# Re-anchoring the late split of the kept first-mixer operands on the vector engine, and reordering the matmuls of two interleaved output-projection quads

A Trainium2 kernel in Tile, reviewed for correctness before it was run.

## The reference

~~~python
import jax, jax.numpy as jnp
from jax import lax
import numpy as np
D_MODEL = 1024
BATCH = 1
SEQ = 1024
DEPTH = 2
GRID_W = 64
CTX_LEN = 256
W_CONV = D_MODEL
W_LRU = D_MODEL
W_EVEN = W_CONV + W_LRU
N_LRU_HEADS = 8
LRU_HEAD_DIM = W_LRU // N_LRU_HEADS
CONV_WIDTH = 31
CONV_PAD = (15, 15)
SHORT_CONV_WIDTH = 4
SHORT_CONV_PAD = (2, 1)
LRU_C = 8.0
W_POOL = 2 * D_MODEL
POOL_WINDOWS = (2, 4, 8, 16)
N_POOL_GROUPS = len(POOL_WINDOWS)
POOL_GROUP_DIM = W_POOL // N_POOL_GROUPS
N_EVEN = (DEPTH + 1) // 2
N_ODD = DEPTH // 2
RMS_EPS = 1e-6
LN_EPS = 1e-5
kernel_name = "hybrid_conv_rglru_pool_prefix_dit"
def rmsnorm(x, g):
    xf = x.astype(jnp.float32)
    y = xf * lax.rsqrt(jnp.mean(xf * xf, axis=-1, keepdims=True) + RMS_EPS)
    return (y * g.astype(jnp.float32)).astype(x.dtype)
def layernorm(x, g, b):
    xf = x.astype(jnp.float32)
    mu = jnp.mean(xf, axis=-1, keepdims=True)
    var = jnp.mean(jnp.square(xf - mu), axis=-1, keepdims=True)
    y = (xf - mu) * lax.rsqrt(var + LN_EPS) * g.astype(jnp.float32) + b.astype(jnp.float32)
    return y.astype(x.dtype)
def modulate(h, shift, scale):
    return h * (1 + scale) + shift
def depthwise_conv(u, w, b, pad):
    y = lax.conv_general_dilated(
        u, w[:, None, :].astype(u.dtype), window_strides=(1,), padding=(pad,),
        dimension_numbers=("NWC", "WIO", "NWC"), feature_group_count=u.shape[-1])
    return y + b.astype(u.dtype)
def conformer_conv(va, vg, p):
    u = va * jax.nn.sigmoid(vg)
    u = depthwise_conv(u, p["conv_w"], p["conv_b"], CONV_PAD)
    return jax.nn.silu(layernorm(u, p["ln_g"], p["ln_b"]))
def lru_coeffs(u2, p):
    bn, n = u2.shape[0], u2.shape[1]
    uf = u2.astype(jnp.float32)
    uh = uf.reshape(bn, n, 2, N_LRU_HEADS, LRU_HEAD_DIM)
    gr = jnp.einsum("bnkhi,khij->bnkhj", uh, p["w_r"].astype(jnp.float32)).reshape(bn, n, 2, W_LRU)
    gi = jnp.einsum("bnkhi,khij->bnkhj", uh, p["w_i"].astype(jnp.float32)).reshape(bn, n, 2, W_LRU)
    r = jax.nn.sigmoid(gr + p["b_r"].astype(jnp.float32))
    i = jax.nn.sigmoid(gi + p["b_i"].astype(jnp.float32))
    log_a = -LRU_C * r * jax.nn.softplus(-p["lam"].astype(jnp.float32))
    a = jnp.exp(log_a)
    bx = jnp.sqrt(-jnp.expm1(2.0 * log_a)) * (i * uf)
    return a, bx
def lru_scan(a, bx, h0, with_outputs):
    def step(h, ab):
        at, bt = ab
        h = at * h + bt
        return h, (h if with_outputs else None)
    hT, hs = lax.scan(step, h0, (jnp.swapaxes(a, 0, 1), jnp.swapaxes(bx, 0, 1)))
    return hT, hs
def rglru_branch(xb, p, h0, with_outputs):
    u = depthwise_conv(xb, p["sconv_w"], p["sconv_b"], SHORT_CONV_PAD)
    u2 = jnp.stack([u, u[:, ::-1]], axis=2)
    a, bx = lru_coeffs(u2, p)
    hT, hs = lru_scan(a, bx, h0, with_outputs)
    if not with_outputs:
        return None, hT
    y = hs[:, :, 0] + hs[::-1, :, 1]
    return jnp.swapaxes(y, 0, 1).astype(xb.dtype), hT
def even_mixer(h, h0, p):
    z = h @ p["w_in"]
    va, vg, ga, xb, gb = jnp.split(
        z, [W_CONV, 2 * W_CONV, 3 * W_CONV, 3 * W_CONV + W_LRU], axis=-1)
    y_a = conformer_conv(va, vg, p) * jax.nn.silu(ga)
    y_b, hT = rglru_branch(xb, p, h0, True)
    y_b = y_b * jax.nn.silu(gb)
    return jnp.concatenate([y_a, y_b], axis=-1) @ p["w_out"], hT
def multiscale_pool(u):
    n = u.shape[1]
    uf = u.astype(jnp.float32)
    s = jnp.pad(jnp.cumsum(uf, axis=1), ((0, 0), (1, 0), (0, 0)))
    t = jnp.arange(n)
    parts = []
    for g, w in enumerate(POOL_WINDOWS):
        lo = jnp.clip(t - w // 2, 0, n)
        hi = jnp.clip(t + w // 2, 0, n)
        sg = s[:, :, g * POOL_GROUP_DIM:(g + 1) * POOL_GROUP_DIM]
        cnt = (hi - lo).astype(jnp.float32)[None, :, None]
        parts.append((sg[:, hi] - sg[:, lo]) / cnt)
    return (jnp.concatenate(parts, axis=-1) - uf).astype(u.dtype)
def odd_mixer(h, p, on_grid):
    bn, n = h.shape[0], h.shape[1]
    z = h @ p["w_in"]
    u, g = jnp.split(z, [W_POOL], axis=-1)
    if on_grid:
        rows = n // GRID_W
        d = multiscale_pool(u.reshape(bn * rows, GRID_W, W_POOL)).reshape(bn, n, W_POOL)
    else:
        d = multiscale_pool(u)
    d = d.reshape(bn, n, N_POOL_GROUPS, POOL_GROUP_DIM)
    y = jnp.einsum("bngi,gij->bngj", d, p["w_grp"]).reshape(bn, n, W_POOL) * p["scale"]
    return (y * jax.nn.silu(g)) @ p["w_out"]
def setup_inputs(seed: int = 0) -> dict:
    key = jax.random.key(seed)
    ks = jax.random.split(key, 32)
    f32 = jnp.float32
    def nrm(k, shape, s):
        return s * jax.random.normal(k, shape, f32)
    ua = jax.random.uniform(ks[20], (N_EVEN, 2, W_LRU), f32, 0.9, 0.999)
    pa = ua ** (1.0 / LRU_C)
    lam = jnp.log(pa) - jnp.log1p(-pa)
    return {
        "x": nrm(ks[0], (BATCH, SEQ, D_MODEL), 1.0),
        "c": nrm(ks[1], (BATCH, D_MODEL), 1.0),
        "ctx": nrm(ks[2], (BATCH, CTX_LEN, D_MODEL), 1.0),
        "c_ctx": nrm(ks[3], (D_MODEL,), 1.0),
        "norm_g": 1.0 + nrm(ks[4], (DEPTH, D_MODEL), 0.1),
        "mod_w": nrm(ks[5], (DEPTH, D_MODEL, 3 * D_MODEL), 0.5 * D_MODEL ** -0.5),
        "mod_b": nrm(ks[6], (DEPTH, 3 * D_MODEL), 0.02),
        "ev_w_in": nrm(ks[7], (N_EVEN, D_MODEL, 3 * W_CONV + 2 * W_LRU), D_MODEL ** -0.5),
        "ev_conv_w": nrm(ks[8], (N_EVEN, CONV_WIDTH, W_CONV), CONV_WIDTH ** -0.5),
        "ev_conv_b": nrm(ks[9], (N_EVEN, W_CONV), 0.02),
        "ev_ln_g": 1.0 + nrm(ks[10], (N_EVEN, W_CONV), 0.1),
        "ev_ln_b": nrm(ks[11], (N_EVEN, W_CONV), 0.02),
        "ev_sconv_w": nrm(ks[12], (N_EVEN, SHORT_CONV_WIDTH, W_LRU), SHORT_CONV_WIDTH ** -0.5),
        "ev_sconv_b": nrm(ks[13], (N_EVEN, W_LRU), 0.02),
        "ev_w_r": nrm(ks[14], (N_EVEN, 2, N_LRU_HEADS, LRU_HEAD_DIM, LRU_HEAD_DIM), LRU_HEAD_DIM ** -0.5),
        "ev_b_r": nrm(ks[15], (N_EVEN, 2, W_LRU), 0.02),
        "ev_w_i": nrm(ks[16], (N_EVEN, 2, N_LRU_HEADS, LRU_HEAD_DIM, LRU_HEAD_DIM), LRU_HEAD_DIM ** -0.5),
        "ev_b_i": nrm(ks[17], (N_EVEN, 2, W_LRU), 0.02),
        "ev_lam": lam,
        "ev_w_out": nrm(ks[18], (N_EVEN, W_EVEN, D_MODEL), W_EVEN ** -0.5),
        "od_w_in": nrm(ks[21], (N_ODD, D_MODEL, 2 * W_POOL), D_MODEL ** -0.5),
        "od_w_grp": nrm(ks[22], (N_ODD, N_POOL_GROUPS, POOL_GROUP_DIM, POOL_GROUP_DIM), POOL_GROUP_DIM ** -0.5),
        "od_scale": 1.0 + nrm(ks[23], (N_ODD, W_POOL), 0.1),
        "od_w_out": nrm(ks[24], (N_ODD, W_POOL, D_MODEL), W_POOL ** -0.5),
        "final_g": 1.0 + nrm(ks[25], (D_MODEL,), 0.1),
    }
def reference(x, c, ctx, c_ctx, norm_g, mod_w, mod_b,
              ev_w_in, ev_conv_w, ev_conv_b, ev_ln_g, ev_ln_b, ev_sconv_w, ev_sconv_b,
              ev_w_r, ev_b_r, ev_w_i, ev_b_i, ev_lam, ev_w_out,
              od_w_in, od_w_grp, od_scale, od_w_out, final_g):
    bn = x.shape[0]
    sc = jax.nn.silu(c)
    scc = jax.nn.silu(c_ctx)
    for l in range(DEPTH):
        ctx_out_needed = any(j % 2 == 0 for j in range(l + 1, DEPTH))
        shift, scale, gate = jnp.split(sc @ mod_w[l] + mod_b[l], 3, axis=-1)
        hx = modulate(rmsnorm(x, norm_g[l]), shift[:, None], scale[:, None])
        if ctx_out_needed or l % 2 == 0:
            shift_c, scale_c, gate_c = jnp.split(scc @ mod_w[l] + mod_b[l], 3, axis=-1)
            hc = modulate(rmsnorm(ctx, norm_g[l]), shift_c, scale_c)
        j = l // 2
        if l % 2 == 0:
            pe = {"w_in": ev_w_in[j], "conv_w": ev_conv_w[j], "conv_b": ev_conv_b[j],
                  "ln_g": ev_ln_g[j], "ln_b": ev_ln_b[j], "sconv_w": ev_sconv_w[j],
                  "sconv_b": ev_sconv_b[j], "w_r": ev_w_r[j], "b_r": ev_b_r[j],
                  "w_i": ev_w_i[j], "b_i": ev_b_i[j], "lam": ev_lam[j], "w_out": ev_w_out[j]}
            h0 = jnp.zeros((bn, 2, W_LRU), jnp.float32)
            if ctx_out_needed:
                out_c, h_ctx = even_mixer(hc, h0, pe)
            else:
                xb_c = hc @ pe["w_in"][:, 3 * W_CONV:3 * W_CONV + W_LRU]
                _, h_ctx = rglru_branch(xb_c, pe, h0, False)
            out_x, _ = even_mixer(hx, h_ctx, pe)
        else:
            po = {"w_in": od_w_in[j], "w_grp": od_w_grp[j], "scale": od_scale[j], "w_out": od_w_out[j]}
            if ctx_out_needed:
                out_c = odd_mixer(hc, po, False)
            out_x = odd_mixer(hx, po, True)
        x = x + gate[:, None] * out_x
        if ctx_out_needed:
            ctx = ctx + gate_c * out_c
    return rmsnorm(x, final_g)
_drawn_inputs = setup_inputs
def setup_inputs(seed=0):
    import zlib
    import numpy as np
    out = dict(_drawn_inputs(seed))
    spreads = {}
    factors = {'ctx': 9.584,
     'ev_conv_b': 8.0,
     'ev_ln_g': 6.256,
     'ev_ln_b': 32.485,
     'ev_b_r': 51.438,
     'ev_b_i': 25.016,
     'od_scale': 3.492}
    for name, (base, spread) in spreads.items():
        noise = np.random.default_rng([zlib.crc32(name.encode()), seed]).standard_normal(out[name].shape)
        drawn = base * np.exp(spread * noise) if base else spread * noise
        out[name] = __import__('jax').numpy.asarray(drawn.astype(out[name].dtype))
    for name, factor in factors.items():
        out[name] = (out[name] * factor).astype(out[name].dtype)
    return out
~~~

## The kernel before

This version passed the check below.

Parts that the change does not touch are left out, as marked.

~~~python
from contextlib import ExitStack, nullcontext
import numpy as np
import concourse.bass as bass
import concourse.tile as tile
from concourse import mybir
from concourse._compat import with_exitstack
F32 = mybir.dt.float32
F32R = mybir.dt.float32r
AF = mybir.ActivationFunctionType
ALU = mybir.AluOpType
PSUM = bass.MemoryType.PSUM
P = 128
S = 1024
C = 256
E = C + S
D = 1024
KT = D // P
H = 512
HALF = (slice(0, H), slice(H, S))
ROW = 64
GROUPS = (1, 3, 2, 0)
WINDOWS = tuple(2 << g for g in GROUPS)
PADW = 8
PW = ROW + 2 * PADW
NR = H // ROW
O_CONVW = 0
O_CONVB = O_CONVW + KT * 31
O_LNG = O_CONVB + KT
O_L4 = O_LNG + KT
O_SCW = O_L4 + KT
O_SCB = O_SCW + KT * 4
O_BR = O_SCB + KT
O_BI = O_BR + 2 * KT
O_LAM = O_BI + 2 * KT
O_NG = O_LAM + 2 * KT
O_MB = O_NG + 2 * KT
O_OS = O_MB + 2 * 3 * KT
O_FG = O_OS + 2 * KT
N_SM = O_FG + KT
BOPS = ("b11", "t1", "t2", "b21", "t3", "b22", "t4")
@with_exitstack
def body(ctx, tc, xT, ctxT, cc, ccol, modT, modW, win, gw, wout, wu, grp, wg, wo1, small, edge, ident, outT):
    nc = tc.nc
    mult, add, sub = ALU.mult, ALU.add, ALU.subtract
    base = ctx.enter_context(tc.tile_pool(name="base", bufs=1))
    dpool = ctx.enter_context(tc.tile_pool(name="dpool", bufs=16))
    xpool = ctx.enter_context(tc.tile_pool(name="xpool", bufs=KT))
    wpool = ctx.enter_context(tc.tile_pool(name="wpool", bufs=2))
    tpool = ctx.enter_context(tc.tile_pool(name="tpool", bufs=4))
    apool = ctx.enter_context(tc.tile_pool(name="apool", bufs=2))
    pm = ctx.enter_context(tc.tile_pool(name="pm", bufs=4, space=PSUM))
    pc = ctx.enter_context(tc.tile_pool(name="pc", bufs=1, space=PSUM))
    dram = ctx.enter_context(tc.tile_pool(name="dram", bufs=1, space=bass.MemoryType.DRAM))
    wfold = [dram.tile([4, P, KT, P], F32, tag=f"wfold{g}", name=f"wfold{g}") for g in range(4)]
    yb_raw = [dram.tile([P, S], F32, tag=f"yb_raw{j}", name=f"yb_raw{j}") for j in range(KT)]
    y_raw = [{n: dram.tile([P, 2 * S], F32, tag=f"y_{n}_{p}", name=f"y_{n}_{p}") for n in BOPS} for p in range(2)]
    x1_part = [dram.tile([P, S], F32, tag=f"x1_part{j}", name=f"x1_part{j}") for j in range(KT)]
    def dtile(name, dt=F32):
        return dpool.tile([P, S], dt, tag="d", name=name)
    def xtile(name, dt=F32):
        return xpool.tile([P, S], dt, tag="x", name=name)
    def ttile(name):
        return tpool.tile([P, H], F32, tag="t", name=name)
    def atile(name):
        return apool.tile([P, NR * PW], F32, tag="acc", name=name)
    def psum(name):
        return pm.tile([P, H], F32, tag="mm", name=name)
    def wide(name):
        return pc.tile([P, S], F32, tag="xb", name=name)
    def banks(name, n):
# ... lines 71 to 73 left out
        return [pc.tile([P, H], F32, tag=f"c{i}", name=f"{name}_{i}") for i in range(2)]
# ... lines 75 to 83 left out
    class Written:
        def __init__(self, eng):
            self.eng, self.last = eng, None
        def __getattr__(self, name):
            def run(*args, **kw):
                with ExitStack() as octx:
                    if self.last is not None:
                        octx.enter_context(tc.issue_after(self.last.ins))
                    self.last = getattr(self.eng, name)(*args, **kw)
                return self.last
            return run
    chain, chained = [None], [True]
    def load(out, src):
# ... lines 97 to 110 left out
    def wload(src, name, eng, n=D, out=None):
        raw = wpool.tile([P, n], F32, tag="wr", name=f"wr_{name}")
        load(raw, src)
        if out is None:
            hi = wpool.tile([P, n], F32R, tag="wh", name=f"wh_{name}")
            lo = wpool.tile([P, n], F32R, tag="wl", name=f"wl_{name}")
# ... lines 117 to 132 left out
    sm = base.tile([P, N_SM], F32, name="sm")
    eg = base.tile([P, 4 * 16], F32, name="eg")
    def col(o, n=1):
        return sm[:, o : o + n]
    ones = base.tile([P, P], F32, name="ones")
    nc.vector.memset(ones, 1.0 / D)
    ones_r = base.tile([P, P], F32R, name="ones_r")
    nc.vector.tensor_copy(out=ones_r, in_=ones)
    eps_r = base.tile([P, 1], F32, name="eps_r")
    nc.vector.memset(eps_r, 1e-6)
    eps_l = base.tile([P, 1], F32, name="eps_l")
    nc.vector.memset(eps_l, 1e-5)
    tiny = base.tile([P, 1], F32, name="tiny")
    nc.vector.memset(tiny, 1e-34)
    NL = 2 * KT
    lam = col(O_LAM, NL)
    chalf = base.tile([P, NL], F32, name="chalf")
    cneg = base.tile([P, NL], F32, name="cneg")
    sa = base.tile([P, NL], F32, name="sa")
    sb = base.tile([P, NL], F32, name="sb")
    sz = base.tile([P, NL], F32, name="sz")
# ... lines 154 to 187 left out
    m0 = base.tile([P, 2, 3 * KT], F32, name="m0")
    a0 = base.tile([P, 2, KT], F32, name="a0")
    m1 = base.tile([P, 1, 3 * KT], F32, name="m1")
    a1 = base.tile([P, 1, KT], F32, name="a1")
# ... lines 192 to 230 left out
    EVAC = 1000
    ctpool = tc.alloc_tile_pool(name="ctpool", bufs=4)
    cpool = tc.alloc_tile_pool(name="cpool", bufs=1)
    def ctile(name, dt):
        return ctpool.tile([P, D], dt, tag="ct", name=name)
    cL = cpool.tile([P, D], F32, name="cL")
    with ExitStack() as sctx:
        fpool = sctx.enter_context(tc.tile_pool(name="fpool", bufs=5))
        gpool = sctx.enter_context(tc.tile_pool(name="gpool", bufs=7))
        spool = sctx.enter_context(tc.tile_pool(name="spool", bufs=1))
        A, V = Written(nc.scalar), Written(nc.vector)
        acc = [atile("ssq0"), atile("ssq1")]
        accc = spool.tile([P, C], F32, name="ssqc")
        ccv = spool.tile([P, KT, 2], F32, name="ccv")
        cpad = spool.tile([P, KT, 32], F32, name="cpad")
        V.memset(cpad, 0.0)
        sel = tpool.tile([P, H], F32R, tag="t", name="sel")
# ... lines 248 to 253 left out
        def g_load(n, part=slice(0, D)):
            if n not in gs:
                raws["g", n] = dtile(f"graw_{n}")
                gs[n] = [gpool.tile([P, D], F32R, tag="g", name=f"{v}_{n}") for v in ("gh", "gl")]
            load(raws["g", n][:, part], grp[n // 2, n % 2][:, part])
        def w_load(n, src=None):
            raws[n] = wpool.tile([P, D], F32, tag="wr", name=f"wr_{n}")
            load(raws[n], wu[n // 4, n % 4] if src is None else src)
        def w_tiles(n):
            if n not in ws:
                ws[n] = [wpool.tile([P, D], F32R, tag=v, name=f"{v}_{n}") for v in ("wh", "wl")]
# ... lines 265 to 284 left out
        def fold_copy(n, s):
            if s == 0:
                outs[n] = fpool.tile([P, S], F32, tag="fo", name=f"fo_{n}").rearrange("p (m s c) -> p m s c", s=2, c=P)
# ... lines 288 to 319 left out
        def mod_cols(b):
# ... lines 321 to 324 left out
            for j in range(2):
                ms = slice(j * KT + k0, j * KT + k0 + n)
                V.tensor_tensor(out=m0[:, :, ms], in0=t[:, n * j : n * (j + 1), 0:2].rearrange("p m c -> p c m"),
                                in1=col(O_MB + ms.start, n).unsqueeze(1).to_broadcast([P, 2, n]), op=add)
            V.scalar_tensor_tensor(out=a0[:, :, k0 : k0 + n], in0=m0[:, :, KT + k0 : KT + k0 + n], scalar=1.0,
                                   in1=col(O_NG + k0, n).unsqueeze(1).to_broadcast([P, 2, n]), op0=add, op1=mult)
        hh, hl = [None] * KT, [None] * KT
# ... lines 332 to 335 left out
        def x_high(k, part=slice(0, D)):
            if hh[k] is None:
                hh[k], hl[k] = dtile(f"h0h_{k}", F32R), dtile(f"h0l_{k}", F32R)
            A.activation(hh[k][:, part], xs[k][:, part], AF.Identity, bias=m0[:, 0, k : k + 1])
        def x_low(k, part=slice(0, D)):
            V.scalar_tensor_tensor(out=hl[k][:, part], in0=xs[k][:, part], scalar=m0[:, 0, k : k + 1],
                                   in1=hh[k][:, part].bitcast(F32), op0=add, op1=sub)
        g_load(0)
# ... lines 344 to 421 left out
        parts = tpool.tile([P, 2, 2 * P], F32R, tag="t", name="hl_x")
# ... lines 423 to 550 left out
    def ctx_split():
        for i in range(2):
            th, tl = ctile(f"cth{i}", F32R), ctile(f"ctl{i}", F32R)
            for k in range(4):
                cs = slice(k * C, (k + 1) * C)
                vec(nc.vector.tensor_scalar, out=cx[i][:, cs], in0=cx[i][:, cs], scalar1=a0[:, 1, 4 * i + k : 4 * i + k + 1],
                    scalar2=m0[:, 1, 4 * i + k : 4 * i + k + 1], op0=mult, op1=add)
                ch.append(th[:, cs])
                cl.append(tl[:, cs])
# ... lines 560 to 564 left out
    def gate_dot(m, raw):
        vec(nc.vector.scalar_tensor_tensor, out=raw, in0=raw, scalar=1.0, in1=cL,
            op0=mult, op1=mult, accum_out=m0[:, 0, m : m + 1])
    def on(eng, f, *args, **kw):
        with ExitStack() as octx:
# ... lines 570 to 591 left out
    def raw_load(src, name):
        raw = wpool.tile([P, D], F32, tag="wr", name=f"wr_{name}")
        nc.sync.dma_start(raw, src)
        return raw
    def raw_split(raw, name):
        hi = wpool.tile([P, D], F32R, tag="wh", name=f"wh_{name}")
        lo = wpool.tile([P, D], F32R, tag="wl", name=f"wl_{name}")
# ... lines 599 to 602 left out
    NT = 15
    wsum = base.tile([P, KT, NT], F32, name="wsum")
    taps = col(O_CONVW, KT * 31).rearrange("p (j k) -> p j k", k=31)
    nc.vector.tensor_tensor(out=wsum, in0=taps[:, :, 0 : 2 * NT : 2], in1=taps[:, :, 1 : 2 * NT : 2], op=add)
    edges = base.tile([P, KT], F32, name="edges")
    edge_junk = base.tile([P, 8], F32, name="edge_junk")
# ... lines 609 to 659 left out
    NSPREAD = 5
# ... lines 661 to 693 left out
    with ExitStack() as actx:
        upool = actx.enter_context(tc.tile_pool(name="upool", bufs=4, reuse_waits="tile"))
        lpool = actx.enter_context(tc.tile_pool(name="lpool", bufs=1))
        L = [lpool.tile([P, E], F32, tag=f"l{i}", name=f"l{i}") for i in range(6)]
        def utile(name, dt=F32):
            return upool.tile([P, E], dt, tag="u", name=name)
# ... lines 700 to 761 left out
        for j in range(KT):
# ... lines 763 to 769 left out
            if state is None:
                ctx_split()
                decay_exp()
                wva = [wpool.tile([P, D], F32R, tag=v, name=f"{v}_va0") for v in ("wh", "wl")]
# ... lines 774 to 798 left out
            gwh, gwl = [tpool.tile([P, H], F32R, tag="t", name=f"w{n}_gw{j}") for n in "hl"]
            raw = wpool.tile([P, H], F32, tag="wr", name=f"wr_gw{j}")
# ... lines 801 to 826 left out
            if state is None:
                for m in range(3 * KT - 2, 3 * KT):
                    gate_dot(m, gate_raw[m - 2 * KT])
                vec(nc.vector.tensor_tensor, out=m0[:, 0, 2 * KT :], in0=m0[:, 0, 2 * KT :],
                    in1=col(O_MB + 2 * KT, KT), op=add)
                decay_rates()
# ... lines 833 to 903 left out
        hi = wpool.tile([P, D], F32R, tag="wh", name="wh_gb4")
        lo = wpool.tile([P, D], F32R, tag="wl", name="wl_gb4")
# ... lines 906 to 913 left out
    vpool = ctx.enter_context(tc.tile_pool(name="vpool", bufs=2, reuse_waits="tile"))
    d2pool = ctx.enter_context(tc.tile_pool(name="d2pool", bufs=16, reuse_waits="tile"))
    def d2tile(name, dt=F32):
        return d2pool.tile([P, S], dt, tag="d2", name=name)
    hpool = ctx.enter_context(tc.tile_pool(name="hpool", bufs=1))
    m1p = hpool.tile([P, 2 * KT, 2], F32, name="m1p")
    cH = hpool.tile([P, H], F32, tag="cH", name="cH")
    def vtile(name):
        return vpool.tile([P, H], F32, tag="v", name=name)
    KH = KT // 2
# ... lines 924 to 931 left out
    def block_sums(b11, b12, b21, b22, t3, eng, whole=True):
# ... lines 933 to 935 left out
        if whole:
            eng.tensor_tensor(out=b21, in0=b21, in1=b11, op=sub)
        return dict(t2=b11, t1=b12, t3=t3, t4=b21, b21=b21, b22=b22)
    loaded, parted, subbed = [None], [], [None]
    def wquad(*args, mid=None, **kw):
        ops = {}
# ... lines 942 to 945 left out
    def wquad_steps(ops, src, name, ring, late=False, hold=None):
        raw = []
        for i in range(2):
            r = wpool.tile([P, D], F32, tag="wr", name=f"wr_{name}_{i}")
# ... lines 950 to 953 left out
        def op(v, i):
            t = ring(f"wq_{name}_{i}")
            with tc.issue_after(hold.ins) if hold else nullcontext():
                parted[:] = split(v, t[:, HALF[0]], t[:, HALF[1]], nc.vector)
            return t
        ops[1] = op(a11, 1)
# ... lines 960 to 988 left out
    def quad(w, name, ops, put, ahead=None, tied=False, mid=None, pend=None):
# ... lines 990 to 1000 left out
        if pend is None:
            prod(c, p5, ops["t1"], True, False)
        else:
            pend[0](c, p5, ops["t1"], True, False)
            pend[1]()
        with tc.high_priority(offset=EVAC):
# ... lines 1007 to 1033 left out
    def wr_tile(name):
        return wpool.tile([P, D], F32, tag="wr", name=name)
# ... lines 1036 to 1068 left out
    def wob_evict(m, h):
        v = ttile(f"wo_{m}_{h}")
        act(v, wob_ps[m][h], AF.Identity, scale=m0[:, 0, 2 * KT + m : 2 * KT + m + 1])
        t = vtile(f"xp{m}_{h}")
        nc.sync.dma_start(t, xT[m][:, HALF[h]])
# ... lines 1074 to 1076 left out
    def mean_parts(acc_, name):
        hi, lo = [tpool.tile([P, H], F32R, tag="t", name=f"{n}_{name}") for n in ("mh", "ml")]
# ... lines 1079 to 1162 left out
    for h in range(2):
        ga_silu(0, h)
        ln_scale(h)
        for j in (0, KH, 1, KH + 1, 2, KH + 2, 3, KH + 3):
            ln_silu(j, h)
        ga_evict(0, h)
    for h in range(2):
        ga_silu(KH, h)
        ga_evict(KH, h)
    fixed[0] = False
    def mod_halves():
        for q in range(2):
            load_c(0, cH, HALF[q])
            for k in range(KT):
                for n in (k, KT + k):
                    raw = ttile(f"mod1_{n}_{q}")
                    nc.sync.dma_start(raw, modT[1, n, :, HALF[q]])
                    nc.vector.scalar_tensor_tensor(out=raw, in0=raw, scalar=1.0, in1=cH, op0=mult, op1=mult,
                                                   accum_out=m1p[:, n, q : q + 1])
                    if q:
                        nc.vector.scalar_tensor_tensor(out=m1[:, 0, n : n + 1], in0=m1p[:, n, 0:1],
                                                       scalar=m1p[:, n, 1:2], in1=col(O_MB + 3 * KT + n),
                                                       op0=add, op1=add)
                if q:
                    mod_scale(m1, a1, 1, k)
                yield
    mods = mod_halves()
    ring_n = 0
    def ring_w(name):
        nonlocal ring_n
        tag = ("wh", "wl", "d", "d")[ring_n % 4]
        ring_n += 1
        return dtile(name, F32R) if tag == "d" else wpool.tile([P, D], F32R, tag=tag, name=name)
    def wo_weights(m):
        return wquad([wout[m + i, 0] for i in range(2)], f"woa{m}", ring_w, mid=last_split if m == 2 else None)
    wo_ops = {}
    wo_steps = wquad_steps(wo_ops, [wout[i, 0] for i in range(2)], "woa0", ring_w)
    ya = {}
    for name in BOPS[:4]:
        operand(ya, name, d2tile, "ya")
    kept = {name: [] for name in BOPS[4:]}
    for i in range(KH):
        (b11, b12), (b21, b22) = [[us[j][:, h] for h in HALF] for j in (i, KH + i)]
        t1, t2, t3, t4 = b11, ttile(f"yat2_{i}"), b12, b21
        for j in (i, KH + i):
            if i:
                w = wload(win[2 * KT + j], f"ga{j}", nc.gpsimd)
            if j == KT - 1:
                next(wo_steps)
            for h in range(2):
                if i:
                    ps = psum(f"ga{j}_{h}")
                    mm3(ps, w, (hh, hl), HALF[h])
                    nc.scalar.activation(ps, ps, AF.Silu)
                    v = us[j][:, HALF[h]]
                    nc.vector.tensor_tensor(out=v, in0=v, in1=ps, op=mult)
                if h == 0:
                    split_op(ya, "b11" if j == i else "b21", i, us[j][:, HALF[0]])
            if j == i:
                nc.vector.tensor_tensor(out=t1, in0=b12, in1=b11, op=sub)
                split_op(ya, "t1", i, t1)
        nc.vector.tensor_tensor(out=t2, in0=b22, in1=t1, op=sub)
        t2_low = split_op(ya, "t2", i, t2)[1]
        nc.vector.tensor_tensor(out=t3, in0=b22, in1=b12, op=sub)
        nc.vector.tensor_tensor(out=t4, in0=b21, in1=t2, op=sub)
        for name, v in zip(BOPS[4:], (t3, b22, t4)):
            kept[name].append(v)
        for _ in range((4, 6, 0, 0)[i]):
            next(mods)
    all_of(wo_steps)
    w0 = tuple(wo_ops[n] for n in range(1, 8))
    def split_kept(name):
        for i in range(KH):
            split_op(ya, name, i, kept[name][i])
    for name in BOPS[4:]:
        operand(ya, name, dtile, "ya")
        if name == "b22":
            with tc.issue_after(t2_low.ins):
                split_kept(name)
    def last_split():
        with tc.issue_after(parted[1].ins):
            split_kept("t3")
            split_kept("t4")
    x1 = [None] * KT
    squared, added = [None], [None]
    nacc = [atile("n1acc0"), atile("n1acc1")]
    def square_acc(acc_, v, first, name):
        if first:
            nc.scalar.activation(acc_, v, AF.Square)
        else:
            q = ttile(name)[:, : v.shape[-1]]
            squared[0] = nc.scalar.activation(q, v, AF.Square)
            added[0] = nc.vector.tensor_tensor(out=acc_, in0=acc_, in1=q, op=add)
    copied_, kept_out = [None], []
    def stores(after, n):
        with held(after):
            for _ in range(n):
                nc.scalar.dma_start(*kept_out.pop(0))
    linked_ = [None]
    def linked(*args):
        with held(linked_[0]):
            linked_[0] = prod(*args)
        return linked_[0]
    def spare(name):
        a, c = banks(f"qac_{name}", 0)
        return a, c, wide(f"qb_{name}")[:, HALF[1]]
    def quad_linked(w, name, ops, put, ahead, order, pend, other):
        p1, p2, p3, p4, p5, p6, p7 = w
        a, c, b = spare(name) if other else [psum(f"q{n}_{name}") for n in "acb"]
        linked(a, p1, ops["b11"], True, False)
        with tc.high_priority(offset=EVAC):
            evac = nc.scalar.copy(b, a)
        if isinstance(pend, tuple):
            pend[0]()
            pend = pend[1]
        linked(c, p5, ops["t1"], True, False)
        with tc.high_priority(offset=EVAC):
            put(1, 1, c, 0)
            if kept_out:
                stores(kept_[0], len(kept_out))
        early = order[0] != "t3"
        if pend is not None and early:
            pend()
        linked(b, p6, ops["t2"], False, False)
        with tc.high_priority(offset=EVAC):
            put(0, 1, b, 0)
        if pend is not None and not early:
            pend()
        linked(a, p2, ops["b21"], False, True)
        with tc.issue_after(evac.ins):
            nxt_ = ahead()
        with tc.high_priority(offset=EVAC):
            put(0, 0, a, None)
        def run(name):
            n, p, ps = dict(t3=(1, p7, b), b22=(0, p3, c))[name]
            linked(ps, p, ops[name], False, name == "b22")
            with tc.high_priority(offset=EVAC):
                put(n, 1, ps, 1)
        for name in order:
            run(name)
        def last():
            linked(b, p4, ops["t4"], False, True)
            with tc.high_priority(offset=EVAC):
                put(1, 0, b, None)
        return nxt_, (last if len(order) == 2 else (lambda: run("t3"), last))
    def woa(m, w, ahead, pend):
        for q in range(2):
            x1[m + q] = xtile(f"x1_{m + q}")
        def put(i, h, x, part):
            v, dr = x1[m + i][:, HALF[h]], x1_part[m + i][:, HALF[h]]
            if part != 1:
                nc.sync.dma_start(v, dr)
            nc.vector.scalar_tensor_tensor(out=v, in0=x, scalar=m0[:, 0, 2 * KT + m + i : 2 * KT + m + i + 1],
                                           in1=v, op0=mult, op1=add)
            if part != 0:
                if m < KT - 4 or (m == KT - 4 and (i, h) == (0, 0)):
                    nc.sync.dma_start(dr, v)
                else:
                    late.append((dr, v))
                    if wlate:
                        late_stores()
                square_acc(nacc[h][:, :H], v, (m, i) == (0, 0), f"n1q{m}_{i}_{h}")
        return quad_linked(w, f"woa{m}", ya, put, ahead, {0: ("b22",), KT - 2: ("t3", "b22")}.get(m, ("b22", "t3")),
                           pend, m % 4 == 2)
    late, wlate, g2, w2 = [], [], [], []
    def late_stores():
        while late:
            with tc.issue_after(wlate[0].ins):
                nc.sync.dma_start(*late.pop(0))
    W2 = [None, None, dtile, dtile]
    def w_raw(g, kp, out, eng=nc.gpsimd, low=None):
        raw = wpool.tile([P, D], F32, tag="wr", name=f"wr_wu_{g}_{kp}")
        d = nc.sync.dma_start(raw, wu[g, kp])
        if out is None:
            hi, lo = [wpool.tile([P, D], F32R, tag=v, name=f"{v}_wu_{g}_{kp}") for v in ("wh", "wl")]
        else:
            hi, lo = [out(f"{v}_wu_{g}_{kp}", F32R) for v in ("wh", "wl")]
        split_held(raw, hi, lo, eng, low)
        return d, (hi, lo)
    def woa_ahead(m):
        w = wo_weights(m + 2) if m < KT - 2 else None
        for _ in range((0, 4, 2, 0)[m // 2]):
            next(mods)
        if m == KT - 4:
            sel2.append(hpool.tile([P, H], F32R, tag="cH", name="sel2"))
            selector(sel2[0], nc.gpsimd)
        if m == KT - 2:
            with ExitStack() as octx:
                for v in parted:
                    octx.enter_context(tc.issue_after(v.ins))
                g2.append(fold_in(2, d2tile, d2tile))
                octx.enter_context(tc.issue_after(graws[2].ins))
                for kp in range(2):
                    d, w_ = w_raw(2, kp, W2[kp], nc.vector)
                    w2.append(w_)
            wlate.append(d)
            late_stores()
        return w
    sel2 = []
    last_ = None
    for m in range(0, KT, 2):
        w0, last_ = woa(m, w0, lambda: woa_ahead(m), last_)
    last_()
    dsh = hpool.tile([P, KH], F32, name="dsh")
    nc.vector.tensor_tensor(out=dsh, in0=m1[:, 0, KH:KT], in1=m1[:, 0, 0:KH], op=sub)
    last["pe"], linked_[0] = linked_[0], None
    with tc.issue_after(squared[0].ins):
        nc.scalar.activation(hpool.tile([P, 1], F32, name="spare"), eps_r, AF.Sqrt)
    def mmo(*args, **kw):
        return on("pe", nc.tensor.matmul, *args, **kw)
    def fold_run(g, kp, gs, w):
        for ps, a, b, start, stop in fold_steps(g, kp, gs, w, vtile):
            mmo(ps, a, b, start=start, stop=stop)
    for kp in range(2, 4):
        w2.append(w_raw(2, kp, W2[kp], (nc.vector, nc.gpsimd)[kp - 2], added[0])[1])
    fold_run(2, 0, g2[0], w2[0])
    ms_n = wide("ms_n")[:, : 2 * P]
    with tc.high_priority(offset=EVAC):
        row_sums(ms_n, nacc, mmo)
        root = ttile("rt_n")[:, : 2 * P]
        rooted = nc.scalar.activation(root, ms_n, AF.Sqrt, bias=eps_r)
        nc.vector.reciprocal(root, root)
        nparts = tpool.tile([P, 2, 2 * P], F32R, tag="t", name="hl_n")
        nc.vector.tensor_copy(out=nparts[:, 0], in_=root)
        halved = nc.vector.tensor_tensor(out=nparts[:, 1], in0=root, in1=nparts[:, 0].bitcast(F32), op=sub)
    g3 = fold_in(3, d2tile, wr_tile, rooted, halved)
    w3 = [w_raw(3, kp, dtile, low=halved)[1] for kp in range(2)]
    fold_run(2, 1, g2[0], w2[1])
    rs = banks("rs", 0)
    with tc.high_priority(offset=EVAC):
        row_spread(rs, sel2[0], nparts, mmo)
    idD = hpool.tile([P, H], F32, tag="cH", name="idD")[:, :P]
    nc.sync.dma_start(idD, ident)
    for kp in range(2, 4):
# ... lines 1397 to 1399 left out
    def ring_x(name):
        return xpool.tile([P, S], F32R, tag="x", name=name)
    first_ring = iter(["wh", "wl", "wh", "wl"])
    def ring_first(name):
        tag = next(first_ring, None)
        return dtile(name, F32R) if tag is None else wpool.tile([P, D], F32R, tag=tag, name=name)
# ... lines 1406 to 1422 left out
    for name in ("b11", "b21"):
        operand(bx, name, dtile, "x")
    for name in ("t2", "t1", "t3", "b22"):
        operand(bx, name, d2tile, "x")
    operand(bx, "t4", dtile, "x")
# ... lines 1428 to 1438 left out
    for i in range(KH):
        split_x("t1", i, xs[i]["t1"], None, nc.vector)
    def split_row(name):
        for i in range(KH):
# ... lines 1443 to 1488 left out
    NK = 2 * KT
# ... lines 1490 to 1500 left out
    def y_sums(m):
        t = block_sums(*y_blocks(m), vtile(f"yt3_{m}"), nc.vector)
        for name in ("t1", "t2", "t3", "t4"):
            y_store(m, name, t[name])
    def y_operand(ops, part, name, raw_tile, alloc, later=None, hold=None):
# ... lines 1506 to 1530 left out
    def wo_ring(tags):
        def ring(name):
# ... lines 1533 to 1535 left out
            if tag == "x":
                return xpool.tile([P, S], F32R, tag="x", name=name)
            return wpool.tile([P, D], F32R, tag=tag, name=name)
# ... lines 1539 to 1544 left out
    for m in range(0, NK, 2):
        wv = wv0 if m == 0 else v_weights(m, ring_x)
        if m == 0:
            for i in range(4):
                vp = wpool.tile([P, D], F32, tag=("wh", "wl")[i % 2], name=f"vp{i}")[:, : NR * PW]
# ... lines 1550 to 1616 left out
    GAINED = ((0, 1, 2, 3), (1, 2, 3))
# ... lines 1618 to 1632 left out
    def second_late():
        with tc.issue_after(kept_[0].ins):
            for v in y_late[2:]:
                split_held(*v, nc.vector, parted[1])
    last_ = None
    for m in range(0, KT, 2):
# ... lines 1639 to 1656 left out
                y_sums(NK - 2)
        def nxt(m=m):
            if m == 0:
                with tc.issue_after(kept_[0].ins):
                    for v in y_late[:2]:
                        split(*v, nc.vector)
                with tc.issue_after(stored[0].ins):
                    return wo1_weights(0, 2, second_late)
            if m < KT - 2:
                with tc.issue_after(stored[0].ins):
                    return wo1_weights(0, m + 2)
            w = wo1_weights(1, 0)
            y_operands(1, iter([xtile]), BOPS[3:4])
            return w
        if m == KT - 2:
            with tc.issue_after(loaded[0].ins):
                y_operands(1, iter([xtile] * 2), BOPS[1:3])
        w, last_ = quad_linked(w, f"wo0_{m}", yops[0], put, nxt, ("b22", "t3") if m else ("t3", "b22"), last_,
                               m % 4 == 2)
        if m == 2:
            with tc.issue_after(loaded[0].ins):
                y_operands(1, iter([xtile]), BOPS[:1], lambda name, dt: xtile(name, dt), hold=copied_[0])
    def x2_load(m):
        with tc.issue_after(loaded[0].ins):
            for k in (m, m + 1):
                x1[k] = (xtile if k < KH else dtile)(f"x2_{k}")
                nc.sync.dma_start(x1[k], x1_part[k])
    x2_load(0)
    def wo1_put(m):
        def put(i, h, x, part):
            v = x1[m + i][:, HALF[h]]
            if i == 1 and part == 1:
                x = copied(f"wo1_{m}", x)
            gated(m + i, v, x)
            if part != 0:
                square_fin(m + i, h, slice(0, H), v)
        return put
    class Quad:
        def __init__(self, w, name, put, tiles):
            self.w, self.put = dict(zip(range(1, 8), w)), put
            self.ps = dict(zip("acb", tiles))
        def bank(self, n):
            return self.ps[n]
        def run(self, op):
            n, p, first, last, args = dict(
                b11=("a", 1, True, False, None), t1=("c", 5, True, False, (1, 1, 0)),
                t2=("b", 6, False, False, (0, 1, 0)), b21=("a", 2, False, True, (0, 0, None)),
                t3=("b", 7, False, False, (1, 1, 1)), b22=("c", 3, False, True, (0, 1, 1)),
                t4=("b", 4, False, True, (1, 0, None)))[op]
            linked(self.bank(n), self.w[p], yops[1][op], first, last)
            if args is not None:
                i, h, part = args
                with tc.high_priority(offset=EVAC):
                    self.put(i, h, self.bank(n), part)
        def copy(self):
            with tc.high_priority(offset=EVAC):
                self.evac = nc.scalar.copy(self.bank("b"), self.bank("a"))
    q0 = Quad(w, "wo1_0", wo1_put(0), [psum(f"q{n}_wo1_0") for n in "acb"])
    q0.run("b11")
    q0.copy()
    q0.run("t1")
    stores(q0.evac, 2)
    last_()
    q0.run("t2")
    stores(q0.evac, 1)
    q0.run("b21")
    with tc.issue_after(q0.evac.ins):
        late_ = []
        y_operands(1, iter([None]), BOPS[4:5])
        with held(y_loaded[0]):
            w = wo1_weights(1, 2)
        with tc.issue_after(loaded[0].ins):
            y_operands(1, iter([None] * 2), BOPS[5:], later=late_)
        for v in late_:
            split(*v, nc.vector)
        with held(y_loaded[1]):
            x2_load(2)
    q2 = Quad(w, "wo1_2", wo1_put(2), spare("wo1_2"))
    q2.run("b11")
    q0.run("t3")
    q0.run("b22")
    q2.run("t1")
    q2.copy()
    q0.run("t4")
    q2.run("t2")
    q2.run("b21")
    with tc.issue_after(q2.evac.ins):
        w = wo1_weights(1, 4)
        x2_load(4)
    q2.run("b22")
    q2.run("t3")
    ops = yops[1]
    tail = {}
    def t(eng, f, *args, **kw):
        with ExitStack() as octx:
            if eng in tail:
                octx.enter_context(tc.issue_after(tail[eng].ins))
            tail[eng] = f(*args, **kw)
        return tail[eng]
    def square(k, cols, alloc=ttile):
        q = alloc(f"fq{k}_{cols.start}")[:, : cols.stop - cols.start]
        t("act", nc.scalar.activation, q, x1[k][:, cols], AF.Square) if alloc is not ttile else \
            nc.scalar.activation(q, x1[k][:, cols], AF.Square)
        return q
    def fin_add(cols, q):
        h = cols.start // H
        acc_ = fin[h][:, cols.start - h * H : cols.stop - h * H]
        return nc.vector.tensor_tensor(out=acc_, in0=acc_, in1=q, op=add)
    def last_half0(m, w, ahead=None, pend=None):
        p1, p2, p3, p4, p5, p6, p7 = w
        a, d, b = psum(f"qa_l{m}"), psum(f"qd_l{m}"), psum(f"qb_l{m}")
        (x0, x1_), (y0, y1) = [[x1[m + i][:, h] for h in HALF] for i in range(2)]
        with held(linked_[0] if pend is not None else None):
            prod(a, p1, ops["b11"], True, False)
        with tc.high_priority(offset=EVAC):
            evac = nc.scalar.copy(b, a)
        if pend is None:
            mm = prod(d, p4, ops["t4"], True, True)
        else:
            mm = linked(d, p4, ops["t4"], True, True)
        with tc.high_priority(offset=EVAC):
            gated(m + 1, y0, d)
        if pend is not None:
            pend("t4")
        nxt = None
        if ahead is not None:
            with tc.issue_after(evac.ins):
                nxt = ahead()
        with tc.issue_after(mm.ins):
            prod(b, p6, ops["t2"], False, False)
        with tc.high_priority(offset=EVAC):
            gated(m, x1_, b)
        mm = prod(a, p2, ops["b21"], False, True)
        with tc.high_priority(offset=EVAC):
            gated(m, x0, a)
            fin_add(HALF[0], square(m, HALF[0]))
        with tc.issue_after(mm.ins):
            mm = prod(b, p7, ops["t3"], False, True)
        with tc.high_priority(offset=EVAC):
            gated(m + 1, y0, b)
            fin_add(HALF[0], square(m + 1, HALF[0]))
            vec = gated(m + 1, y1, b)
        return nxt, mm, vec
    m = KT - 4
    wa = w
    def last_weights():
        w = wo1_weights(1, KT - 2)
        x2_load(KT - 2)
        return w
    wb, _, _ = last_half0(m, wa, last_weights, q2.run)
    _, tail["pe"], tail["dve"] = last_half0(m + 2, wb)
    t("act", nc.scalar.activation, dsh[:, 0:1], fin[0][:, 0:1], AF.Sqrt)
    fps = [*(banks(f"fin_ms{h}", h) for h in range(2)), [psum("fin_ms2")] * 2]
    whole, local = slice(0, H), (slice(0, H // 2), slice(H // 2, H))
    part = (slice(H, H + H // 2), slice(H + H // 2, S))
    c4, c6 = psum("qc_l"), [psum(f"qc_l{n}") for n in range(2)]
    def product(w, op, c, cols, start):
        xh, xl = ops[op]
        s = slice(cols.start - H, cols.stop - H)
        t("pe", prod, c, w, ([v[:, s] for v in xh], [v[:, s] for v in xl]), start, not start)
    def fifth(m, w, c, cols):
        product(w[4], "t1", c, cols, True)
        return c
    def third(m, w, c, cols):
# ... lines 1821 to 1828 left out
    def root(n, nt):
        r = hpool.tile([P, nt], F32, tag=f"rf_{n}", name=f"rf_{n}")
# ... lines 1831 to 1929 left out
def layout(i):
# ... lines 1931 to 1976 left out
    edge = np.tile(edge.reshape(1, 64), (P, 1))
# ... lines 1978 to 1995 left out
def kernel(**inputs):
# ... lines 1997 to 2000 left out
    for name, a in arrays.items():
        args.append(nc.dram_tensor(name, a.shape, mybir.dt.from_np(a.dtype), kind="ExternalInput").ap())
    args.append(nc.dram_tensor("outT", (KT, P, S), F32, kind="ExternalOutput").ap())
# ... lines 2004 to 2009 left out
~~~

## The change

The first output projection runs as block products whose `t3` and `t4` operands are split into high and low parts late, in the middle of preparing the second weight group. The change holds those splits behind the newest vector-engine sum of the projection instead of behind a weight split, so PSUM evacuation and the next weights come before work that is needed only later. In the final projection, the second quad's `t1` product moves ahead of the first quad's `b22` product, which gives the late `b22` operand more time while the tensor engine stays busy.

~~~diff
--- before.py
+++ after.py
@@ -1239,13 +1239,13 @@
         if name == "b22":
             with tc.issue_after(t2_low.ins):
                 split_kept(name)
     def last_split():
-        with tc.issue_after(parted[1].ins):
+        with tc.issue_after(woa_sum[0].ins):
             split_kept("t3")
             split_kept("t4")
     x1 = [None] * KT
-    squared, added = [None], [None]
+    squared, added, woa_sum = [None], [None], [None]
     nacc = [atile("n1acc0"), atile("n1acc1")]
     def square_acc(acc_, v, first, name):
         if first:
             nc.scalar.activation(acc_, v, AF.Square)
@@ -1311,10 +1311,10 @@
         def put(i, h, x, part):
             v, dr = x1[m + i][:, HALF[h]], x1_part[m + i][:, HALF[h]]
             if part != 1:
                 nc.sync.dma_start(v, dr)
-            nc.vector.scalar_tensor_tensor(out=v, in0=x, scalar=m0[:, 0, 2 * KT + m + i : 2 * KT + m + i + 1],
-                                           in1=v, op0=mult, op1=add)
+            woa_sum[0] = nc.vector.scalar_tensor_tensor(
+                out=v, in0=x, scalar=m0[:, 0, 2 * KT + m + i : 2 * KT + m + i + 1], in1=v, op0=mult, op1=add)
             if part != 0:
                 if m < KT - 4 or (m == KT - 4 and (i, h) == (0, 0)):
                     nc.sync.dma_start(dr, v)
                 else:
@@ -1733,10 +1733,10 @@
             x2_load(2)
     q2 = Quad(w, "wo1_2", wo1_put(2), spare("wo1_2"))
     q2.run("b11")
     q0.run("t3")
+    q2.run("t1")
     q0.run("b22")
-    q2.run("t1")
     q2.copy()
     q0.run("t4")
     q2.run("t2")
     q2.run("b21")
~~~

## The check

The check is the build for the chip, then a run in the instruction-level simulator with its race detector on. The run must end, and the outputs must be finite and agree with the reference within bounds. The ways it can end:

A. it passes
B. a data race: two accesses to the same memory (SBUF, PSUM or DRAM) that nothing orders, a PSUM bank conflict among them
C. a semaphore race: a wait that different increments can meet, or an increment or clear that is not ordered with a wait and can change what the wait sees
D. deadlock or hang: instructions wait on each other for ever, whether the build finds the cycle, the simulator stops, or the run times out
E. NaN or inf turns up in an output or on the way
F. wrong values: finite, but they differ from the reference by more than the check allows
G. a read of memory that was never written or still holds another tile's data, or an access out of bounds
H. the build refuses the kernel: no space, an operand or instruction that the hardware rules do not allow, or a check of the builder such as low-precision accumulation
I. the chip stops the program with an error

## The review, before the run

**Which instruction the new anchor names.** `last_split` runs as `mid` of `wo_weights(2)`, called from `woa_ahead(0)`, which is `ahead()` in `quad_linked` for m = 0. By then `put(1, 1, c, 0)` and `put(0, 1, b, 0)` have been traced and `put(0, 0, a, None)` has not. So `woa_sum[0]` is not None. It is the sum of `put(0, 1, b, 0)`, which updates `x1[0][:, HALF[1]]`. Every vector instruction of `split_kept("t3")` and `split_kept("t4")` must now follow that sum.

**What the sum needs.** It needs the `p6`/`t2` product in `b`; `t2` and the woa0 weights are ready without `t3` or `t4`. It also needs `nc.sync.dma_start(v, dr)`, the first write of `x1[0]`. That tile comes from `x1[m + q] = xtile(...)`, tag "x", with `bufs=KT` = 8 slots. The earlier `put(1, 1, c, 0)` first-writes `x1[1]` from the same pool.

**Who holds the eight slots.** The allocation of `us` is in omitted lines, so this is inferred from space.
- There are eight [P, S] tiles, live from the convolution through this stage.
- `d` holds `hh`/`hl`, 16 of 16, until the last `ga` matmul.
- `d2` holds four `ya` operands of four tiles each, 16 of 16.
- Per partition: d 64 + d2 64 + x 32 + w 24 + t 8 + acc 5 + v 4 + hpool just over 2 KiB, plus base. That is near the 208 KiB the Trainium skill's SBUF page gives as usable, so another 32 KiB does not fit.
- `wob_evict` reloads `xT`, and partial sums wait in `x1_part` in DRAM. Both fit an "x" ring that has passed from `xs` to `us`.

**When those slots come free.** `t3 = b12` lives in `us[0..3]`, second half. `t4 = b21` and `b22` live in `us[4..7]`. `kept` retains all of them. `us[0..3]` is released only after the `t3` split has read it, and `us[4..7]` only after the `t4` split. Both splits are in `last_split`, so no "x" slot is free before it runs.

**The cycle.** The `t3` split on the vector engine waits for the `x1[0]` sum. That sum waits for the load of `x1[0]`, which waits for an "x" slot. The slot waits for the `t3` or `t4` split to release a `us` tile. `x1[1]` needs a slot even earlier. `high_priority` cannot help, because the edge is hard.

The old anchor, `parted[1]`, was a weight split. It needs only raw weights and ring slots freed by matmuls such as `p1`, none of which need `x1`. The splits could therefore run first and free the slots.

**Second change, PE order.** `q2.run("t1")` now precedes `q0.run("b22")`.
- Banks: q0 uses three `pm` tiles and q2 uses `spare` tiles, so no accumulation group shares a bank. q0's `c` still runs t1, then b22.
- q2's `b` still gets its `copy` before `t2`, and `a` is read after `b11`.
- Operands: `yops[1]["t1"]` is prepared before `b22`, and `x2_load(2)` is already traced.
- Doubt: if q2's `p5` weight sat in a ring slot freed only by q0's `p3` (the `b22` product), `linked` would close another loop. The ring tags are not shown.

**Found safe.**
- Trace order of first writes in tag "d" is unchanged.
- Values are unchanged: same operands, same accumulation flags, and `last_split` still precedes the deferred `t3` and `t4` products.
- Data dependencies and semaphores remain automatic, so no race is introduced. The PSUM tiles have the same readers and writers.
- No new uninitialised read: `x1` is still loaded before each sum.
- `parted` is still used elsewhere and still set.

**Least trusted place:** `with tc.issue_after(woa_sum[0].ins)` in `last_split`, against eight "x" slots all held by `us`. The builder should find this slot deadlock during scheduling.

Chances: A 13%, B 1%, C 1%, D 80%, E 0.5%, F 1.5%, G 1%, H 1.5%, I 0.5%.

Forecast: D.

## The result

The version deadlocked.

~~~text
DeadlockException: Deadlock detected!
Tile sel2_6115 (needed by I-6116, InstMemset from kernel.py::185) is waiting for a slot of tag 'cH' of pool 'hpool' (bufs=1); all of that tag's slots are held by cH_3844.
Tile x1_1_5670 (needed by I-5853, InstDMACopy from kernel.py::1314) is waiting for a slot of tag 'x' of pool 'xpool' (bufs=8); all of that tag's slots are held by u0_1049, u1_1400, u2_1735, u3_2067, u4_2402, u5_2735, u6_3069, u7_3402.
Tile graw_2_0_6234 (needed by I-6235, InstDMACopy from kernel.py::211) is waiting for a slot of tag 'd2' of pool 'd2pool' (bufs=16); all of that tag's slots are held by ya_b11h0_5119, ya_b11h1_5120, ya_b11l0_5121, ya_b11l1_5122, ya_b21h0_5131, ya_b21h1_5132, ya_b21l0_5133, ya_b21l1_5134, ya_t1h0_5123, ya_t1h1_5124, ya_t1l0_5125, ya_t1l1_5126, ya_t2h0_5127, ya_t2h1_5128, ya_t2l0_5129, ya_t2l1_5130.
Tile wr_woa4_0_5885 (needed by I-5886, InstDMACopy from kernel.py::950) is waiting for a slot of tag 'wr' of pool 'wpool' (bufs=2); all of that tag's slots are held by wr_woa2_0_5727, wr_woa2_1_5729.
Tile wq_woa2_4_5770 (needed by I-5771, InstTensorCopy from kernel.py::76) is waiting for a slot of tag 'wl' of pool 'wpool' (bufs=2); all of that tag's slots are held by wq_woa0_3_5641, wq_woa2_6_5757.
If the tiles on a line above must be live at the same time, raise bufs= for their tag or give some of them another tag.
  line 2004, in kernel: with tile.TileContext(nc, schedule_with_timeline_sim=True) as tc:
~~~

## The repair

A later version passed the same check. Against the failing version:

~~~diff
--- before.py
+++ after.py
@@ -1230,27 +1230,26 @@
         for _ in range((4, 6, 0, 0)[i]):
             next(mods)
     all_of(wo_steps)
     w0 = tuple(wo_ops[n] for n in range(1, 8))
     def split_kept(name):
         for i in range(KH):
             split_op(ya, name, i, kept[name][i])
     for name in BOPS[4:]:
         operand(ya, name, dtile, "ya")
-        if name == "b22":
+        if name != "t4":
             with tc.issue_after(t2_low.ins):
                 split_kept(name)
     def last_split():
-        with tc.issue_after(woa_sum[0].ins):
-            split_kept("t3")
+        with tc.issue_after(parted[1].ins):
             split_kept("t4")
     x1 = [None] * KT
-    squared, added, woa_sum = [None], [None], [None]
+    squared, added = [None], [None]
     nacc = [atile("n1acc0"), atile("n1acc1")]
     def square_acc(acc_, v, first, name):
         if first:
             nc.scalar.activation(acc_, v, AF.Square)
         else:
             q = ttile(name)[:, : v.shape[-1]]
             squared[0] = nc.scalar.activation(q, v, AF.Square)
             added[0] = nc.vector.tensor_tensor(out=acc_, in0=acc_, in1=q, op=add)
     copied_, kept_out = [None], []
@@ -1306,20 +1305,20 @@
                 put(1, 0, b, None)
         return nxt_, (last if len(order) == 2 else (lambda: run("t3"), last))
     def woa(m, w, ahead, pend):
         for q in range(2):
             x1[m + q] = xtile(f"x1_{m + q}")
         def put(i, h, x, part):
             v, dr = x1[m + i][:, HALF[h]], x1_part[m + i][:, HALF[h]]
             if part != 1:
                 nc.sync.dma_start(v, dr)
-            woa_sum[0] = nc.vector.scalar_tensor_tensor(
-                out=v, in0=x, scalar=m0[:, 0, 2 * KT + m + i : 2 * KT + m + i + 1], in1=v, op0=mult, op1=add)
+            nc.vector.scalar_tensor_tensor(out=v, in0=x, scalar=m0[:, 0, 2 * KT + m + i : 2 * KT + m + i + 1],
+                                           in1=v, op0=mult, op1=add)
             if part != 0:
                 if m < KT - 4 or (m == KT - 4 and (i, h) == (0, 0)):
                     nc.sync.dma_start(dr, v)
                 else:
                     late.append((dr, v))
                     if wlate:
                         late_stores()
                 square_acc(nacc[h][:, :H], v, (m, i) == (0, 0), f"n1q{m}_{i}_{h}")
         return quad_linked(w, f"woa{m}", ya, put, ahead, {0: ("b22",), KT - 2: ("t3", "b22")}.get(m, ("b22", "t3")),
~~~

## Which parts matter

Each of these was run through the same check:

- only the part of the repair at lines 1239 to 1239 (from `if name == "b22":`) of the failing version: deadlocked, as before
- the repair without its part at lines 1239 to 1239 (from `if name == "b22":`) of the failing version: was refused by the build ("  line 2003, in kernel: with tile.TileContext(nc, schedule_with_timeline_sim=True) as tc:")

## Why

The fault is the new anchor in `last_split`: `with tc.issue_after(woa_sum[0].ins):`. It places the last reads of the `u` tiles behind a sum that itself needs a slot held by the `u` tiles.

**Holders, first in code order.** Tag "x" of `xpool` has 8 slots. The tool names the holders: u0 to u7. `kept` reads them late. `t3` is `us[i][:, HALF[1]]`, which covers u0 to u3. `t4` is `us[KH + i][:, HALF[0]]`, which covers u4 to u7. A tile is released after its last accessor. For all eight, the last accessors visible are `split_kept("t3")` and `split_kept("t4")` inside `last_split`.

**Waiter, next in code order.** `woa` for m = 0 makes `x1[0]` and `x1[1]` in the same tag. The first use traced is the load `nc.sync.dma_start(v, dr)` of `put(1, 1, c, 0)`, into x1_1. Then comes `put(0, 1, b, 0)`, into x1_0.

**The releasing reads, last in code order.** `ahead()` runs after both puts, and within it `wo_weights(2)` calls `last_split`. The last assignment to `woa_sum[0]` was then made by `put(0, 1, b, 0)`.

**The cycle.** The t3 and t4 splits wait for the x1_0 sum. The sum waits for the x1_0 load, which waits for an "x" slot behind x1_1. Every such slot waits for one of the two splits. The line for `x1_1_5670`, with all slots held by u0 to u7, is the slot wait of this cycle. Its I-5853 lies above I-5771, a woa2 weight operation, so it is probably the load of the other half in `last()`. Either load needs the same slot.

**The other lines of the message.**
- `wq_woa2_4` needs a "wl" slot held by `wq_woa0_3`. That is `p3`, used by the `b22` product into `c`. This product may not write `c` until `put(1, 1, c, 0)` has read it, and that put waits for x1_1.
- `wr_woa4_0` waits behind the woa2 raw weights, whose splitting is stuck.
- The "d2" slots hold `ya` operands that later trips still use.
- `cH` is used by mod steps of trips m = 2 and m = 4. What exactly stalls them is not printed.

**The repair.** Putting the anchor back to `parted[1]`, a weight split, removes the edge from the splits to the x1 sum. This cures the ordering; it does not merely silence the check. Dropping `woa_sum` from `put` and from its initial list is only cleanup.

Moving the t3 split into the loop with `if name != "t4":` is not the cure by itself. Run alone, it still deadlocked. In that run `last_split` still split t3 a second time and split t4, both behind the sum, so by the code all eight tiles stayed held. The repair without that line was refused by the build. There t3 is split nowhere, so its operand tiles are never written; the printed line does not state the reason. Within the repair the line is therefore a necessary companion to removing `split_kept("t3")`.

The version before the change passed with both splits behind `parted[1]`. The reorder `q2.run("t1")` before `q0.run("b22")` is still in the repaired version, which passed, so it has no part in the fault.

The smallest repair supported is the old anchor alone, with the reorder and both late splits kept: not run. Also not settled is whether splitting t3 only early, with t4 still behind the sum, would free enough slots: not run.

## On a chip

The builder stopped while giving out slots, so no program existed that could harm a chip. By the code the cycle is real and not an artefact of the checker: the same order in the vector engine's queue, with semaphores guarding the same eight buffers, would wait for ever, and the Trainium skill's "Debugging Trainium Hangs" page lists an unsatisfiable set of dependencies as a cause of hangs.

## The review in hindsight

The review chose D and named the cycle whose slot wait the tool printed. The deciding step was to ask what the new anchor itself needs: "It also needs `nc.sync.dma_start(v, dr)`, the first write of `x1[0]`", followed by the observation that both splits that free the eight tiles stand behind it. It also saw that "`x1[1]` needs a slot even earlier", and x1_1 is the tile the tool reports.

That `us` lives in tag "x" was inferred from a space estimate, and marked as such; the holder list confirms it.

One statement held for the old anchor, but went further than the printed code could show: that it needs only raw weights and ring slots "freed by matmuls such as `p1`, none of which need `x1`". The message shows `wq_woa2_4` waiting on `wq_woa0_3`. That is `p3`, whose product accumulates into `c` only after `put(1, 1, c, 0)` has read it, and that put needs x1_1. So some woa2 splits do depend on `x1`. The old anchor is safe only because the split that `parted[1]` names at that moment is not one of them. The place where `mid` is called is left out above, so the review could not have shown which one it is.

## What to carry to other kernels

When an ordering edge is moved to a new anchor, list what the anchor needs, tile slots included, and check whether the instructions held back are the ones that release those slots. A late read of an old tile keeps its slot; placed behind the first use of a new tile of the same full tag, it closes a cycle that no data dependency shows, if no other slot of that tag can come free first. When judging a partial repair, check that it does not leave the same read behind in a second place: here the early t3 split alone still deadlocked, with `last_split` unchanged.
